# A change to a kernel

A Trainium2 kernel in Tile. Each change is traced through the code before it is run; then its result is given, and at the end why.

## The inputs

From the reference program:

~~~python
D_MODEL = 1024
BATCH = 1
SEQ = 1024
DEPTH = 2
F32 = jnp.float32
CTX_LEN = 256
GRID_W = 64
N_EVEN = (DEPTH + 1) // 2
N_ODD = DEPTH // 2
RMS_EPS = 1e-6
NEG_BIG = -1e30
F_MIN = 1e-30
A_WIDTH = D_MODEL
A_HEADS = 8
A_BLOCK = A_WIDTH // A_HEADS
A_CONV = 4
A_C = 8.0
B_HEADS = 16
B_KV_HEADS = 4
B_HEAD_DIM = 64
B_GROUP = B_HEADS // B_KV_HEADS
B_WIDTH = B_HEADS * B_HEAD_DIM
B_KV_WIDTH = B_KV_HEADS * B_HEAD_DIM
WINDOW = 128
ROPE_BASE = 10000.0
ATTN_SCALE = B_HEAD_DIM ** -0.5
C_EXPAND = 128
C_HEADS = D_MODEL // C_EXPAND
C_FDIM = C_HEADS * C_EXPAND
C_VDIM = D_MODEL
C_HEAD_V = C_VDIM // C_HEADS
C_CHUNK = 64
EVEN_IN = 2 * A_WIDTH + 2 * B_WIDTH + 2 * B_KV_WIDTH
EVEN_MIX = A_WIDTH + B_WIDTH
ODD_IN = 3 * C_FDIM + 2 * C_VDIM
kernel_name = 'hybrid_rglru_swa_hgrn2_dit'
_drawn_inputs = setup_inputs
def setup_inputs(seed: int = 0) -> dict:
    key = jax.random.key(seed)
    ks = jax.random.split(key, 24)
    D = D_MODEL
    def nrm(k, shape, s):
        return jax.random.normal(k, shape, F32) * s
    u = jax.random.uniform(ks[14], (N_EVEN, 2, A_WIDTH), F32, 0.9, 0.999)
    sig = u ** (1.0 / A_C)
    return {
        'x': nrm(ks[0], (BATCH, SEQ, D), 1.0),
        'c': nrm(ks[1], (BATCH, D), 1.0),
        'ctx': nrm(ks[2], (BATCH, CTX_LEN, D), 1.0),
        'c_ctx': nrm(ks[3], (D,), 1.0),
        'ada_w': nrm(ks[4], (DEPTH, D, 3 * D), 0.5 * D ** -0.5),
        'ada_b': nrm(ks[5], (DEPTH, 3 * D), 0.02),
        'norm_w': 1.0 + nrm(ks[6], (DEPTH, D), 0.05),
        'ev_w_in': nrm(ks[7], (N_EVEN, D, EVEN_IN), D ** -0.5),
        'ev_conv_w': nrm(ks[8], (N_EVEN, A_CONV, A_WIDTH), A_CONV ** -0.5),
        'ev_conv_b': nrm(ks[9], (N_EVEN, A_WIDTH), 0.02),
        'ev_rg_wx': nrm(ks[10], (N_EVEN, 2, A_HEADS, A_BLOCK, A_BLOCK), A_BLOCK ** -0.5),
        'ev_rg_bx': nrm(ks[11], (N_EVEN, 2, A_WIDTH), 0.02),
        'ev_rg_wa': nrm(ks[12], (N_EVEN, 2, A_HEADS, A_BLOCK, A_BLOCK), A_BLOCK ** -0.5),
        'ev_rg_ba': nrm(ks[13], (N_EVEN, 2, A_WIDTH), 0.02),
        'ev_rg_lambda': jnp.log(sig) - jnp.log1p(-sig),
        'ev_sink': nrm(ks[15], (N_EVEN, B_HEADS), 0.5),
        'ev_w_out': nrm(ks[16], (N_EVEN, EVEN_MIX, D), EVEN_MIX ** -0.5),
        'od_w_in': nrm(ks[17], (N_ODD, D, ODD_IN), D ** -0.5),
        'od_lb_raw': nrm(ks[18], (N_ODD, C_FDIM), 1.0),
        'od_gnorm_w': 1.0 + nrm(ks[19], (N_ODD, C_HEAD_V), 0.05),
        'od_w_out': nrm(ks[20], (N_ODD, C_VDIM, D), C_VDIM ** -0.5),
        'final_norm_w': 1.0 + nrm(ks[21], (D,), 0.05),
    }
def setup_inputs(seed=0):
    import zlib
    import numpy as np
    out = dict(_drawn_inputs(seed))
    spreads = {}
    factors = {'ctx': 2.708, 'ev_rg_bx': 8.0, 'ev_rg_ba': 39.859, 'ev_sink': 64.0, 'od_gnorm_w': 6.188}
    for name, (base, spread) in spreads.items():
        noise = np.random.default_rng([zlib.crc32(name.encode()), seed]).standard_normal(out[name].shape)
        drawn = base * np.exp(spread * noise) if base else spread * noise
        out[name] = __import__('jax').numpy.asarray(drawn.astype(out[name].dtype))
    for name, factor in factors.items():
        out[name] = (out[name] * factor).astype(out[name].dtype)
    return out
~~~

## The kernel

This version passes the check below. Parts that the changes do not touch are left out, as marked.

~~~python
from contextlib import ExitStack
import numpy as np
import concourse.bass as bass
import concourse.tile as tile
from concourse import mybir
from concourse._compat import with_exitstack
from concourse.masks import make_identity
F32 = mybir.dt.float32
F32R = mybir.dt.float32r
U8 = mybir.dt.uint8
AF = mybir.ActivationFunctionType
ALU = mybir.AluOpType
AX = mybir.AxisListType.X
PSUM = bass.MemoryType.PSUM
DRAM = bass.MemoryType.DRAM
D = 1024
NL = 1024
NX = 256
T = NL + NX
CHUNKS = [(0, 512), (512, 512), (1024, 256)]
W = 1284
CTX0 = 1028
# ... lines 23 to 29 left out
def backbone_kernel(ctx: ExitStack, tc: tile.TileContext, a: dict, out, dbg=None):
    nc = tc.nc
    dbg = dbg or {}
    V, S, G, PE, SY = nc.vector, nc.scalar, nc.gpsimd, nc.tensor, nc.sync
    def open_pool(name, bufs=1, **kw):
        st = ExitStack()
        return st.enter_context(tc.tile_pool(name=name, bufs=bufs, **kw)), st
    dram = ctx.enter_context(tc.tile_pool(name="dram", bufs=1, space=DRAM))
    ya_d = dram.tile([8, 128, T], F32, tag="ya_d", name="ya_d")
    gb_d = dram.tile([8, 128, T], F32, tag="gb_d", name="gb_d")
    q_d = dram.tile([4, 128, 4, T], F32, tag="q_d", name="q_d")
    k_d = dram.tile([4, 2, 64, T], F32, tag="k_d", name="k_d")
    h1_d = dram.tile([128, 8, NL], F32, tag="h1_d", name="h1_d")
    y_d = dram.tile([128, 8, NL], F32, tag="y_d", name="y_d")
    const = ctx.enter_context(tc.tile_pool(name="const", bufs=1))
    wp = ctx.enter_context(tc.tile_pool(name="wp", bufs=1))
    def ctile(shape, name, dt=F32):
        return const.tile(shape, dt, tag=name, name=name)
    def cload(name, shape, dt=F32):
        t = ctile(shape, "c_" + name, dt)
        SY.dma_start(t, a[name])
        return t
    def load_w(src, n=1024):
        raw = wp.tile([128, 1024], F32, tag="w_raw", name="w_raw", bufs=2)
        hi = wp.tile([128, 1024], F32R, tag="w_hi", name="w_hi", bufs=2)
        lo = wp.tile([128, 1024], F32R, tag="w_lo", name="w_lo", bufs=2)
        SY.dma_start(raw[:, :n], src)
        S.copy(hi[:, :n], raw[:, :n])
        G.tensor_tensor(out=lo[:, :n], in0=raw[:, :n], in1=hi.bitcast(F32)[:, :n], op=ALU.subtract)
        return hi, lo
    def mm3(ps, terms):
        n = len(terms) * 3
        i = 0
        for whi, wlo, xhi, xlo in terms:
            for l, r in ((whi, xhi), (whi, xlo), (wlo, xhi)):
                PE.matmul(ps, l, r, start=(i == 0), stop=(i == n - 1))
                i += 1
    eps_c = ctile([128, 1], "eps")
    V.memset(eps_c, EPS)
    tiny_c = ctile([128, 1], "tiny")
    V.memset(tiny_c, 1e-30)
    ones_m = ctile([128, 128], "ones_m")
# ... lines 72 to 82 stand in the diff
                               op0=ALU.add, op1=ALU.mult)
    def norm_rs(np_, psp, xin, n):
        sq = np_.tile([128, 8, n], F32, tag="n_sq", name="n_sq", padded_shape=[128, 8, 512])
        S.activation(sq, xin, AF.Square)
        ss = np_.tile([128, n], F32, tag="n_ss", name="n_ss", padded_shape=[128, 512])
        V.tensor_reduce(out=ss, in_=sq.rearrange("p k t -> p t k"), axis=AX, op=ALU.add)
        ps = psp.tile([128, 512], F32, tag="mm", name="n_ps", bufs=4)
        PE.matmul(ps[:, :n], ones_m, ss, start=True, stop=True)
        rs = np_.tile([128, n], F32, tag="n_rs", name="n_rs", padded_shape=[128, 512])
# ... lines 92 to 110 stand in the diff
    vp, vp_st = open_pool("vp")
# ... lines 112 to 137 stand in the diff
        ps = psp.tile([128, 512], F32, tag="mm", name="mm", bufs=4)
        whi, wlo = w
        mm3(ps[:, :n], [(whi[:, k * 128:k * 128 + 128], wlo[:, k * 128:k * 128 + 128],
                         u[c][0][:, k], u[c][1][:, k]) for k in range(8)])
        return ps[:, :n]
    rg, rg_st = open_pool("rg", side="right")
    convw = rg.tile([128, 32], F32, tag="convw", name="convw")
    convb = rg.tile([128, 8], F32, tag="convb", name="convb")
    rgb = rg.tile([128, 2, 2, 8], F32, tag="rgb", name="rgb")
    lam = rg.tile([128, 2, 8], F32, tag="lam", name="lam")
    for t_, n_ in ((convw, "convwT"), (convb, "convbT"), (rgb, "rgbT"), (lam, "lamT")):
        SY.dma_start(t_, a[n_])
    spos = rg.tile([128, 2, 8], F32, tag="spos", name="spos")
    sneg = rg.tile([128, 2, 8], F32, tag="sneg", name="sneg")
    l1 = rg.tile([128, 2, 8], F32, tag="l1", name="l1")
    l2 = rg.tile([128, 2, 8], F32, tag="l2", name="l2")
    l3 = rg.tile([128, 2, 8], F32, tag="l3", name="l3")
    V.tensor_scalar(out=l1, in0=lam, scalar1=-1.0, scalar2=None, op0=ALU.mult)
    V.tensor_tensor(out=l2, in0=l1, in1=lam, op=ALU.min)
    S.activation(l2, l2, AF.Exp)
    V.tensor_scalar(out=l3, in0=l2, scalar1=2.0, scalar2=None, op0=ALU.add)
    V.reciprocal(l3, l3)
    V.tensor_tensor(out=l2, in0=l2, in1=l3, op=ALU.mult)
    V.tensor_tensor(out=l3, in0=l2, in1=l2, op=ALU.mult)
    V.tensor_scalar(out=spos, in0=l3, scalar1=1.0 / 17, scalar2=None, op0=ALU.mult)
    for d_ in (15, 13, 11, 9, 7, 5, 3):
        V.scalar_tensor_tensor(out=spos, in0=spos, scalar=1.0 / d_, in1=l3, op0=ALU.add, op1=ALU.mult)
    V.scalar_tensor_tensor(out=spos, in0=spos, scalar=1.0, in1=l2, op0=ALU.add, op1=ALU.mult)
    V.tensor_scalar(out=l1, in0=l1, scalar1=0.0, scalar2=None, op0=ALU.max)
    V.scalar_tensor_tensor(out=spos, in0=spos, scalar=2.0, in1=l1, op0=ALU.mult, op1=ALU.add)
    V.tensor_scalar(out=sneg, in0=spos, scalar1=8.0, scalar2=None, op0=ALU.mult)
    V.tensor_scalar(out=spos, in0=spos, scalar1=-8.0, scalar2=None, op0=ALU.mult)
    xoff = [1, 513, 1029]
    goff = [0, 512, CTX0]
    for j in range(8):
        X = rg.tile([128, W + 3], F32, tag="X", name="X", bufs=2)
        V.memset(X[:, 0:1], 0.0)
        V.memset(X[:, 1025:1029], 0.0)
        V.memset(X[:, 1285:1287], 0.0)
        w = load_w(a["w0"][j])
        for c, (o, n) in enumerate(CHUNKS):
            ps = gemm_block(w, c, psA)
            S.copy(X[:, xoff[c]:xoff[c] + n], ps)
        gw = load_w(a["rgw"][j], 512)
        uc = rg.tile([128, W], F32, tag="uc", name="uc")
        V.tensor_scalar(out=uc, in0=X[:, 0:W], scalar1=convw[:, j * 4:j * 4 + 1],
                        scalar2=convb[:, j:j + 1], op0=ALU.mult, op1=ALU.add)
        for k in range(1, 4):
            V.scalar_tensor_tensor(out=uc, in0=X[:, k:k + W], scalar=convw[:, j * 4 + k:j * 4 + k + 1],
                                   in1=uc, op0=ALU.mult, op1=ALU.add)
        uh = rg.tile([128, W], F32R, tag="uh", name="uh")
        ul = rg.tile([128, W], F32R, tag="ul", name="ul")
        S.copy(uh, uc)
        V.tensor_tensor(out=ul, in0=uc, in1=uh.bitcast(F32), op=ALU.subtract)
        sga = rg.tile([128, T], F32, tag="sga", name="sga", bufs=2)
        w = load_w(a["w0"][8 + j])
        for c, (o, n) in enumerate(CHUNKS):
# ... lines 195 to 237 stand in the diff
    SY.dma_start(cosT, a["cosT"])
    SY.dma_start(sinT, a["sinT"])
    wv = [load_w(a["wv0"][i]) for i in range(2)]
    for tb in range(TB):
        c, o = (2, tb * 128 - 1024) if tb >= 8 else (tb // 4, (tb % 4) * 128)
        ps = psA.tile([128, 512], F32, tag="mm", name="mm_v", bufs=4)[:, :256]
        mm3(ps, [(u[c][0][:, k, o:o + 128], u[c][1][:, k, o:o + 128],
                  wv[k // 4][0][:, (k % 4) * 256:(k % 4) * 256 + 256],
                  wv[k // 4][1][:, (k % 4) * 256:(k % 4) * 256 + 256]) for k in range(8)])
        S.copy(v_sb[:, tb], ps)
# ... lines 248 to 265 stand in the diff
                V.tensor_tensor(out=t4, in0=po, in1=cosT[:, o:o + n], op=ALU.mult)
                V.tensor_tensor(out=t1, in0=t1, in1=t2, op=ALU.subtract)
# ... lines 268 to 316 stand in the diff
    psA_st.close()
    hp, hp_st = open_pool("hp", side="right")
    acc = []
    for c, (o, n) in enumerate(CHUNKS):
        t_ = hp.tile([128, 8, n], F32, tag=f"acc{c}", name=f"acc{c}")
        SY.dma_start(t_, a["hT"][:, o * 8:(o + n) * 8])
        acc.append(t_)
    at, at_st = open_pool("at")
    psB, psB_st = open_pool("psB", space=PSUM)
    mask = at.tile([128, 640], F32, tag="mask", name="mask")
    mask7 = at.tile([128, 512], F32, tag="mask7", name="mask7")
    SY.dma_start(mask, a["mask"])
    SY.dma_start(mask7, a["mask"][:, 0:512])
    V.memset(mask7[:, 256:384], 0.0)
# ... lines 331 to 343 stand in the diff
                                       in1=acc[c][:, m], op0=ALU.mult, op1=ALU.add)
    def ytiles():
        yh, yl = [], []
        for c, (o, n) in enumerate(CHUNKS):
            yh.append(at.tile([128, 2, n], F32R, tag=f"yh{c}", name=f"yh{c}", bufs=2))
            yl.append(at.tile([128, 2, n], F32R, tag=f"yl{c}", name=f"yl{c}", bufs=2))
        return yh, yl
    def attn_unit(kv, qt, qo, khh, kll, keys, msk, gb, go, ybuf):
        c0 = keys[0][2]
        c1 = keys[-1][2] + keys[-1][1]
        nk = c1 - c0
        mx = at.tile([128, 4], F32, tag="mx", name="mx", bufs=3)
        nm = at.tile([128, 4], F32, tag="nm", name="nm", bufs=3)
        es = at.tile([128, 4], F32, tag="es", name="es", bufs=3)
        dn = at.tile([128, 4], F32, tag="dn", name="dn", bufs=3)
        P = []
        for h in range(4):
            s = psB.tile([128, 1024], F32, tag="s", name="s", bufs=2)
            q_ = qt[:, h, qo:qo + 128]
# ... lines 363 to 369 stand in the diff
                S.copy(p[:, :nk], s[:, c0:c1])
            else:
                V.tensor_tensor_reduce(out=p[:, :nk], in0=s[:, c0:c1], in1=msk, scale=1.0, scalar=NEG,
                                       op0=ALU.add, op1=ALU.max, accum_out=mx[:, h:h + 1])
        V.scalar_tensor_tensor(out=nm, in0=mx, scalar=-0.125, in1=nsink[:, 4 * kv:4 * kv + 4],
                               op0=ALU.mult, op1=ALU.min)
        V.tensor_tensor(out=es, in0=nm, in1=nsink[:, 4 * kv:4 * kv + 4], op=ALU.subtract)
        S.activation(es, es, AF.Exp)
        for h in range(4):
            S.activation(P[h][:, :nk], P[h][:, :nk], AF.Exp, scale=0.125, bias=nm[:, h:h + 1],
                         accum_out=dn[:, h:h + 1])
        V.tensor_tensor(out=dn, in0=dn, in1=es, op=ALU.add)
        V.reciprocal(dn, dn)
        for h in range(4):
            V.tensor_scalar(out=P[h][:, :nk], in0=P[h][:, :nk], scalar1=dn[:, h:h + 1], scalar2=None,
                            op0=ALU.mult)
# ... lines 386 to 396 stand in the diff
            for half in range(2):
                PE.matmul(po[half * 64:half * 64 + 64], v_sb[:, kb, kv * 64:kv * 64 + 64],
# ... lines 399 to 415 stand in the diff
                    keys, msk = [(NL, 256, 0)], None
                else:
                    b = o // 128 + i
                    if b == 0:
                        keys, msk = [(0, 256, 256), (NL, 256, 512)], mask[:, 128:640]
                    elif b == 7:
                        keys, msk = [(768, 256, 256), (NL, 256, 512)], mask7
                    else:
                        keys, msk = [(b * 128 - 128, 384, 128), (NL, 256, 512)], mask
# ... lines 425 to 460 stand in the diff
    SY.dma_start(lm_f, a["lmask"])
    V.tensor_copy(lmask, lm_f)
    gnw = gl.tile([128, 1], F32, tag="gnw", name="gnw")
    SY.dma_start(gnw, a["gnw"])
    lbx = gl.tile([128, 8], F32, tag="lbx", name="lbx")
    SY.dma_start(lbx, a["lbT"])
    lb = gl.tile([128, 8], F32, tag="lb", name="lb")
    oml = gl.tile([128, 8], F32, tag="oml", name="oml")
    V.tensor_tensor(out=lbx, in0=lbx, in1=lbx, op=ALU.subtract)
    S.activation(lbx, lbx, AF.Exp)
    V.reciprocal(lb, lbx)
    V.tensor_tensor(out=lbx, in0=lbx, in1=lb, op=ALU.mult)
    V.tensor_tensor(out=lb, in0=lbx, in1=lbx, op=ALU.subtract)
    V.tensor_scalar(out=oml, in0=lb, scalar1=-1.0, scalar2=1.0, op0=ALU.mult, op1=ALU.add)
    for h in range(8):
        if h % 2 == 0:
            wv = [load_w(a["wv1"][h // 2, i]) for i in range(2)]
            Vt = []
            for tb in range(TB):
                c, o = (2, tb * 128 - 1024) if tb >= 8 else (tb // 4, (tb % 4) * 128)
                ps = psC.tile([128, 512], F32, tag="mm", name="mm_v", bufs=4)[:, :256]
# ... lines 482 to 488 stand in the diff
        F = gl.tile([128, 2, T], F32, tag="F", name="F")
        KK = gl.tile([128, 2, T], F32, tag="KK", name="KK", bufs=2)
        for d in range(2):
            w = load_w(a["w1"][h, d])
            for c, (o, n) in enumerate(CHUNKS):
                ps = gemm_block(w, c, psC)
                S.activation(F[:, d, o:o + n], ps, AF.Sigmoid)
                S.activation(KK[:, d, o:o + n], ps, AF.Sigmoid, scale=-1.0)
        q = gl.tile([128, NL], F32, tag="q", name="q")
        og = gl.tile([128, NL], F32, tag="og", name="og")
        for i_, dst in ((2, q), (3, og)):
            w = load_w(a["w1"][h, i_])
            for c in range(2):
                o, n = CHUNKS[c]
                ps = gemm_block(w, c, psC)
                S.activation(dst[:, o:o + n], ps, AF.Sigmoid)
                V.tensor_tensor(out=dst[:, o:o + n], in0=dst[:, o:o + n], in1=ps, op=ALU.mult)
        V.tensor_scalar(out=F, in0=F, scalar1=oml[:, h:h + 1], scalar2=lb[:, h:h + 1],
                        op0=ALU.mult, op1=ALU.add)
        V.tensor_scalar(out=F, in0=F, scalar1=F_MIN, scalar2=None, op0=ALU.max)
        V.tensor_scalar(out=KK, in0=KK, scalar1=oml[:, h:h + 1], scalar2=None, op0=ALU.mult)
        QQ = gl.tile([128, 2, NL], F32, tag="QQ", name="QQ")
        V.tensor_tensor(out=QQ, in0=q.unsqueeze(1).to_broadcast([128, 2, NL]),
                        in1=custom(F, T, [[-T, 2], [1, NL]]), op=ALU.mult)
        AP_ = gl.tile([128, 8, 32], F32, tag="AP", name="AP")
        AT = gl.tile([128, 8, 128], F32, tag="AT", name="AT")
        lv = psC.tile([128, 8, 32], F32, tag="lv", name="lv", bufs=1, padded_shape=[128, 16, 32])
        for i in range(32):
            c, r = i // 4, i % 4
            for d in range(2):
                PE.matmul(lv[32 * r:32 * r + 32, c], KK[:, d, i * 32:i * 32 + 32], q[:, i * 32:i * 32 + 32],
                          start=(d == 0), stop=(d == 1))
        V.tensor_copy(AP_, lv)
        tot, nb = F, T
        for j in range(7):
            hb = 1 << j
            if j < 5:
                KC = gl.tile([128, NL], F32, tag="KC", name="KC")
                S.copy(KC.rearrange("p (b e i) -> p b e i", e=2, i=hb),
                       custom(KK, 0, [[2 * hb, NL // (2 * hb)], [T + hb, 2], [1, hb]]))
# ... lines 529 to 538 left out
            elif j == 5:
                lv = psC.tile([128, 8, 32], F32, tag="lv", name="lv", bufs=1, padded_shape=[128, 16, 32])
                for i in range(32):
                    c, r = i // 4, i % 4
                    t_ = i ^ 1
# ... lines 544 to 547 left out
            else:
                lv = psC.tile([128, 8, 64], F32, tag="lv", name="lv", bufs=1)
                for c in range(8):
                    for s_ in range(2):
                        t_ = 1 - s_
# ... lines 553 to 564 left out
            tot, nb = nt, nb // 2
# ... lines 566 to 590 left out
        for half in range(2):
# ... lines 592 to 606 left out
            pt = psC.tile([128, 4, 128], F32, tag="st", name="pt", bufs=2)
# ... lines 608 to 618 left out
    NA = 6
    ya_, yb_, h2 = [], [], []
    for c in range(2):
        o, n = CHUNKS[c]
        t_ = fp.tile([128, 8, n], F32, tag=f"h2{c}", name=f"h2{c}")
        SY.dma_start(t_, h1_d[:, :, o:o + n])
        h2.append(t_)
    def load_y(c, k0, k1, tag):
        o, n = CHUNKS[c]
        k = k1 - k0
        r_ = fp.tile([128, k, n], F32, tag="yr" + tag, name="yr")
        hi = fp.tile([128, k, n], F32R, tag=f"yhi{c}{tag}", name="yhi")
        lo = fp.tile([128, k, n], F32R, tag=f"ylo{c}{tag}", name="ylo")
        SY.dma_start(r_, y_d[:, k0:k1, o:o + n])
        S.copy(hi, r_)
        V.tensor_tensor(out=lo, in0=r_, in1=hi.bitcast(F32), op=ALU.subtract)
        return hi, lo
    ya_ = [load_y(c, 0, NA, "a") for c in range(2)]
    for m in range(8):
        w = load_w(a["wo1m"][m], NA * 128)
        for c in range(2):
            ps = psC.tile([128, 512], F32, tag="mm", name="mm_o", bufs=4)
            mm3(ps, [(w[0][:, k * 128:k * 128 + 128], w[1][:, k * 128:k * 128 + 128],
                      ya_[c][0][:, k], ya_[c][1][:, k]) for k in range(NA)])
            V.scalar_tensor_tensor(out=h2[c][:, m], in0=ps, scalar=mods[:, 1, 16 + m, 0:1],
                                   in1=h2[c][:, m], op0=ALU.mult, op1=ALU.add)
    ws = [load_w(a["wo1k"][i]) for i in range(8 - NA)]
    for c in range(2):
        o, n = CHUNKS[c]
        yb_ = load_y(c, NA, 8, "b")
        for m in range(8):
            ps = psC.tile([128, 512], F32, tag="mm", name="mm_o", bufs=4)
            mm3(ps, [(ws[k][0][:, m * 128:m * 128 + 128], ws[k][1][:, m * 128:m * 128 + 128],
                      yb_[0][:, k], yb_[1][:, k]) for k in range(8 - NA)])
            V.scalar_tensor_tensor(out=h2[c][:, m], in0=ps, scalar=mods[:, 1, 16 + m, 0:1],
                                   in1=h2[c][:, m], op0=ALU.mult, op1=ALU.add)
        rs = norm_rs(fp, psC, h2[c], n)
        for m in range(8):
            V.scalar_tensor_tensor(out=h2[c][:, m], in0=h2[c][:, m], scalar=fnw[:, m:m + 1], in1=rs,
                                   op0=ALU.mult, op1=ALU.mult)
        SY.dma_start(out[:, :, o:o + n], h2[c])
    fp_st.close()
    psC_st.close()
def layout(x, c, ctx, c_ctx, ada_w, ada_b, norm_w, ev_w_in, ev_conv_w, ev_conv_b, ev_rg_wx,
           ev_rg_bx, ev_rg_wa, ev_rg_ba, ev_rg_lambda, ev_sink, ev_w_out, od_w_in, od_lb_raw,
           od_gnorm_w, od_w_out, final_norm_w):
    def cols(v):
        return v.reshape(-1, 128).T
    h = np.concatenate([x[0], ctx[0]], axis=0).T.reshape(8, 128, T)
# ... lines 668 to 683 stand in the diff
    ev = np.arange(0, 64, 2)
    for base, heads in [(1024, range(4))] + [(2560, range(4 * g, 4 * g + 4)) for g in range(4)]:
        for p in range(2):
            ids.append(np.concatenate([base + hh * 64 + ev + p for hh in heads]))
    ids += [3584 + np.arange(j * 128, j * 128 + 128) for j in range(8)]
    r["w0"] = np.stack([wblock(wi, i) for i in ids])
    r["wv0"] = np.stack([wblock(wi[i * 512:i * 512 + 512], np.arange(1280, 1536)) for i in range(2)])
    r["convwT"] = ev_conv_w[0].reshape(4, 8, 128).transpose(2, 1, 0).reshape(128, 32)
    r["convbT"] = cols(ev_conv_b[0])
    r["rgw"] = np.stack([ev_rg_wx[0], ev_rg_wa[0]], axis=1).transpose(2, 3, 0, 1, 4).reshape(8, 128, 512)
    r["rgbT"] = np.stack([ev_rg_bx[0], ev_rg_ba[0]], axis=0).reshape(2, 2, 8, 128).transpose(3, 0, 1, 2)
    r["lamT"] = ev_rg_lambda[0].reshape(2, 8, 128).transpose(2, 0, 1)
    r["sink"] = ev_sink
    r["wo0"] = ev_w_out[0].reshape(16, 128, D)
    pos = np.arange(NL)
    inv = (np.float32(10000.0) ** (-np.arange(0, 32, 2, dtype=np.float32) / np.float32(32))).astype(np.float32)
    ang = np.concatenate([(pos // 64).astype(np.float32)[:, None] * inv,
                          (pos % 64).astype(np.float32)[:, None] * inv], axis=-1).astype(np.float64)
    r["cosT"] = np.tile(np.cos(ang).astype(np.float32).T, (4, 1))
    r["sinT"] = np.tile(np.sin(ang).astype(np.float32).T, (4, 1))
    i = np.arange(128)
    m = np.zeros((128, 640), np.float32)
    m[:, 0:128][i[None, :] < i[:, None]] = NEG
# ... lines 707 to 709 left out
    r["w1"] = np.stack([np.stack([wblock(w1, b + hh * 128 + np.arange(128)) for b in (0, 1024, 3072, 4096)])
                        for hh in range(8)])
    r["wv1"] = np.stack([np.stack([wblock(w1[i * 512:i * 512 + 512], 2048 + g * 256 + np.arange(256))
                                   for i in range(2)]) for g in range(4)])
    r["lbT"] = cols(od_lb_raw)
    r["gnw"] = od_gnorm_w.reshape(128, 1)
    wo = od_w_out[0]
    r["wo1m"] = np.stack([wblock(wo[:768], b * 128 + np.arange(128)) for b in range(8)])
    r["wo1k"] = wo[768:].reshape(2, 128, D)
    x_ = (i[:, None] % 32) ^ (np.arange(256)[None, :] % 32)
    r["lmask"] = np.stack([(x_ >> j) == 1 for j in range(5)], axis=1).astype(np.float32)
    return {k: np.ascontiguousarray(v) for k, v in r.items()}
# ... lines 722 to 735 left out
~~~

## The check

Each version is built for the chip and then run in the instruction-level simulator with its race detector on. The run must end, and the outputs must be finite and agree with the reference within bounds. A version can fail by a data race, a semaphore race, a deadlock, NaN or inf, wrong values, a read of memory that it has not written, or a refusal by the build. The simulator fills memory that was never written with NaN and refuses most reads of bytes that still belong to an earlier tile. Tile gives a tile its slot at its first write; tiles of one tag take their slots in the order in which the code first writes them, while other ready work may be reordered; a deadlock over slots is found when the kernel is built.

## Change 1, to the kernel above

~~~diff
--- before.py
+++ after.py
@@ -72,11 +72,30 @@
     V.memset(ones_m, 1.0 / D)
     ident = ctile([128, 128], "ident")
     make_identity(nc, ident)
-    cc = cload("cT", [128, 8, 2])
+    cc = ctile([128, 8, 32], "cc")
     adab = cload("adabT", [128, 48])
     normw = cload("normwT", [128, 16])
     mods = ctile([128, 2, 24, 2], "mods")
     amul = ctile([128, 2, 8, 2], "amul")
+    def ada_mod(wpool, psp, l, m0, nb):
+        ng = nb // 4
+        ps = psp.tile([128, 512], F32, tag="mm", name="ps_m", bufs=4)
+        for k in range(8):
+            wt = wpool.tile([128, nb * 128], F32, tag="ada", name="ada")
+            SY.dma_start(wt, a["ada_w"][l, k * 128:k * 128 + 128, m0 * 128:(m0 + nb) * 128])
+            for g in range(ng):
+                PE.matmul(ps[32 * g:32 * g + 32], cc[:, k], wt[:, g * 512:g * 512 + 512],
+                          start=(k == 0), stop=(k == 7))
+        p_ = 32 * ng
+        row = wpool.tile([128, 512], F32, tag="adar", name="adar")
+        S.copy(row[:p_], ps[:p_])
+        pc = psp.tile([128, 4, 128], F32, tag="mm", name="ps_c", bufs=4)
+        for b in range(4):
+            PE.transpose(pc[:, b, 0:p_], row[:p_, b * 128:b * 128 + 128], ident[:p_, :p_])
+        V.tensor_tensor(out=mods[:, l, m0:m0 + nb].rearrange("p (g b) c -> p g b c", b=4),
+                        in0=pc[:, :, 0:p_].rearrange("p b (g x) -> p g b x", x=32)[:, :, :, 0:2],
+                        in1=adab[:, l * 24 + m0:l * 24 + m0 + nb].rearrange("p (g b) -> p g b", b=4)
+                        .unsqueeze(3).to_broadcast([128, ng, 4, 2]), op=ALU.add)
     def ada_mul(l):
         nw = normw[:, l * 8:l * 8 + 8].unsqueeze(2).to_broadcast([128, 8, 2])
         V.scalar_tensor_tensor(out=amul[:, l], in0=mods[:, l, 8:16, :], scalar=1.0, in1=nw,
@@ -92,19 +111,21 @@
         S.activation(rs, ps[:, :n], AF.Sqrt, bias=eps_c)
         V.reciprocal(rs, rs)
         return rs
-    def make_u(up, np_, psp, xin, c, l):
+    def norm_x(np_, psp, xin, n):
+        rs = norm_rs(np_, psp, xin, n)
+        for k in range(8):
+            (G if k % 2 else V).tensor_tensor(out=xin[:, k], in0=xin[:, k], in1=rs, op=ALU.mult)
+        return xin
+    def make_u(up, xn, c, l):
         n = CHUNKS[c][1]
         cond = 1 if c == 2 else 0
-        rs = norm_rs(np_, psp, xin, n)
         hi = up.tile([128, 8, n], F32R, tag=f"u_hi{c}", name=f"u_hi{c}")
         lo = up.tile([128, 8, n], F32R, tag=f"u_lo{c}", name=f"u_lo{c}")
-        un = np_.tile([128, 8, n], F32, tag="n_sq", name="n_un", padded_shape=[128, 8, 512])
         for k in range(8):
-            V.tensor_tensor(out=un[:, k], in0=xin[:, k], in1=rs, op=ALU.mult)
-            S.activation(un[:, k], un[:, k], AF.Identity, scale=amul[:, l, k, cond:cond + 1],
+            S.activation(xn[:, k], xn[:, k], AF.Identity, scale=amul[:, l, k, cond:cond + 1],
                          bias=mods[:, l, k, cond:cond + 1])
-            V.tensor_copy(hi[:, k], un[:, k])
-            (V if k % 2 else G).tensor_tensor(out=lo[:, k], in0=un[:, k], in1=hi[:, k].bitcast(F32),
+            V.tensor_copy(hi[:, k], xn[:, k])
+            (V if k % 2 else G).tensor_tensor(out=lo[:, k], in0=xn[:, k], in1=hi[:, k].bitcast(F32),
                                               op=ALU.subtract)
         return hi, lo
     psA, psA_st = open_pool("psA", space=PSUM)
@@ -112,26 +133,29 @@
     v_sb = vp.tile([128, TB, 256], F32, tag="v_sb", name="v_sb")
     up, up_st = open_pool("u0")
     p0, p0_st = open_pool("p0", side="right")
-    xin = []
-    for c, (o, n) in enumerate(CHUNKS):
-        x_t = p0.tile([128, 8, n], F32, tag=f"xin{c}", name=f"xin{c}")
-        xin.append(x_t)
+    xin = [None] * 3
+    for c in (2, 0, 1):
+        o, n = CHUNKS[c]
+        xin[c] = p0.tile([128, 8, n], F32, tag=f"xin{c}", name=f"xin{c}")
+    SY.dma_start(xin[2], a["hT"][:, 8192:10240])
     SY.dma_start(xin[0], a["hT"][:, 0:4096])
+    craw = p0.tile([128, 8, 2], F32, tag="craw", name="craw")
+    SY.dma_start(craw, a["cT"])
     sig = p0.tile([128, 8, 2], F32, tag="sig", name="sig")
-    S.activation(sig, cc, AF.Sigmoid)
-    V.tensor_tensor(out=cc, in0=cc, in1=sig, op=ALU.mult)
-    ps_m = psA.tile([128, 512], F32, tag="mm", name="ps_m", bufs=4)
-    for b in range(16):
-        wt = p0.tile([128, 8, 128], F32, tag="ada", name="ada", bufs=4)
-        SY.dma_start(wt, a["ada0"][b])
-        for k in range(8):
-            PE.matmul(ps_m[:, 2 * b:2 * b + 2], wt[:, k], cc[:, k], start=(k == 0), stop=(k == 7))
-    V.tensor_tensor(out=mods[:, 0, 0:16], in0=ps_m[:, 0:32].rearrange("p (b c) -> p b c", c=2),
-                    in1=adab[:, 0:16].unsqueeze(2).to_broadcast([128, 16, 2]), op=ALU.add)
+    S.activation(sig, craw, AF.Sigmoid)
+    V.memset(cc, 0.0)
+    V.tensor_tensor(out=cc[:, :, 0:2], in0=craw, in1=sig, op=ALU.mult)
+    apool, apool_st = open_pool("apool", bufs=2, side="right")
+    for c in (2, 0):
+        norm_x(p0, psA, xin[c], CHUNKS[c][1])
+    ada_mod(apool, psA, 0, 0, 16)
+    SY.dma_start(xin[1], a["hT"][:, 4096:8192])
+    apool_st.close()
     ada_mul(0)
-    SY.dma_start(xin[1], a["hT"][:, 4096:8192])
-    SY.dma_start(xin[2], a["hT"][:, 8192:10240])
-    u = [make_u(up, p0, psA, xin[c], c, 0) for c in range(3)]
+    u = [None] * 3
+    u[2] = make_u(up, xin[2], 2, 0)
+    u[0] = make_u(up, xin[0], 0, 0)
+    u[1] = make_u(up, norm_x(p0, psA, xin[1], 512), 1, 0)
     p0_st.close()
     def gemm_block(w, c, psp):
         n = CHUNKS[c][1]
@@ -195,43 +219,53 @@
             ps = gemm_block(w, c, psA)
             S.activation(sga[:, o:o + n], ps, AF.Sigmoid)
             V.tensor_tensor(out=sga[:, o:o + n], in0=sga[:, o:o + n], in1=ps, op=ALU.mult)
-        R = rg.tile([128, 2, W], F32, tag="R", name="R")
-        I = rg.tile([128, 2, W], F32, tag="I", name="I")
-        A = rg.tile([128, 2, W], F32, tag="A", name="A")
+        ys = []
         for d in range(2):
+            R = rg.tile([128, W], F32, tag="R", name="R", bufs=2)
+            I = rg.tile([128, W], F32, tag="I", name="I", bufs=2)
+            A = rg.tile([128, W], F32, tag="A", name="A", bufs=2)
+            M = rg.tile([128, W], F32, tag="M", name="M", bufs=2)
             for g_, dst in ((1, R), (0, I)):
                 m = (d * 2 + g_) * 128
                 for o, n in ((0, 512), (512, 512), (1024, 260)):
                     ps = psA.tile([128, 512], F32, tag="gate", name="gate", bufs=3)
                     mm3(ps[:, :n], [(gw[0][:, m:m + 128], gw[1][:, m:m + 128],
                                      uh[:, o:o + n], ul[:, o:o + n])])
-                    S.activation(dst[:, d, o:o + n], ps[:, :n], AF.Sigmoid,
-                                 bias=rgb[:, g_, d, j:j + 1])
-        for d in range(2):
-            S.activation(A[:, d], R[:, d], AF.Exp, scale=spos[:, d, j:j + 1])
-            S.activation(R[:, d], R[:, d], AF.Tanh, scale=sneg[:, d, j:j + 1])
-        V.tensor_tensor(out=I, in0=I, in1=uc.unsqueeze(1).to_broadcast([128, 2, W]), op=ALU.mult)
-        M = rg.tile([128, 2, W], F32, tag="M", name="M")
-        S.activation(M, A, AF.Square)
-        V.scalar_tensor_tensor(out=R, in0=M, scalar=1.0, in1=R, op0=ALU.add, op1=ALU.mult)
-        S.activation(R, R, AF.Sqrt, bias=tiny_c)
-        V.tensor_tensor(out=I, in0=I, in1=R, op=ALU.mult)
-        yf, yb_ = M[:, 0], M[:, 1]
-        V.tensor_tensor_scan(out=yf[:, CTX0:W], data0=A[:, 0, CTX0:W], data1=I[:, 0, CTX0:W],
-                             initial=0.0, op0=ALU.mult, op1=ALU.add)
-        V.tensor_tensor_scan(out=yf[:, 0:NL], data0=A[:, 0, 0:NL], data1=I[:, 0, 0:NL],
-                             initial=yf[:, W - 1:W], op0=ALU.mult, op1=ALU.add)
-        V.tensor_tensor_scan(out=yb_[:, CTX0:W][:, ::-1], data0=A[:, 1, CTX0:W][:, ::-1],
-                             data1=I[:, 1, CTX0:W][:, ::-1], initial=0.0, op0=ALU.mult, op1=ALU.add)
-        V.tensor_tensor_scan(out=yb_[:, 0:NL][:, ::-1], data0=A[:, 1, 0:NL][:, ::-1],
-                             data1=I[:, 1, 0:NL][:, ::-1], initial=yb_[:, CTX0:CTX0 + 1],
-                             op0=ALU.mult, op1=ALU.add)
+                    S.activation(dst[:, o:o + n], ps[:, :n], AF.Sigmoid, bias=rgb[:, g_, d, j:j + 1])
+            G.tensor_tensor(out=I, in0=I, in1=uc, op=ALU.mult)
+            S.activation(A, R, AF.Exp, scale=spos[:, d, j:j + 1])
+            S.activation(R, R, AF.Tanh, scale=sneg[:, d, j:j + 1])
+            S.activation(M, A, AF.Square)
+            V.scalar_tensor_tensor(out=R, in0=M, scalar=1.0, in1=R, op0=ALU.add, op1=ALU.mult)
+            S.activation(R, R, AF.Sqrt, bias=tiny_c)
+            V.tensor_tensor(out=I, in0=I, in1=R, op=ALU.mult)
+            if d == 0:
+                V.tensor_tensor_scan(out=M[:, CTX0:W], data0=A[:, CTX0:W], data1=I[:, CTX0:W],
+                                     initial=0.0, op0=ALU.mult, op1=ALU.add)
+                V.tensor_tensor_scan(out=M[:, 0:NL], data0=A[:, 0:NL], data1=I[:, 0:NL],
+                                     initial=M[:, W - 1:W], op0=ALU.mult, op1=ALU.add)
+            else:
+                V.tensor_tensor_scan(out=M[:, CTX0:W][:, ::-1], data0=A[:, CTX0:W][:, ::-1],
+                                     data1=I[:, CTX0:W][:, ::-1], initial=0.0, op0=ALU.mult, op1=ALU.add)
+                V.tensor_tensor_scan(out=M[:, 0:NL][:, ::-1], data0=A[:, 0:NL][:, ::-1],
+                                     data1=I[:, 0:NL][:, ::-1], initial=M[:, CTX0:CTX0 + 1],
+                                     op0=ALU.mult, op1=ALU.add)
+            ys.append(M)
+        yf, yb_ = ys
         V.tensor_tensor(out=yf[:, 0:NL], in0=yf[:, 0:NL], in1=yb_[:, 0:NL], op=ALU.add)
         V.tensor_tensor(out=yf[:, CTX0:W], in0=yf[:, CTX0:W], in1=yb_[:, CTX0:W], op=ALU.add)
         V.tensor_tensor(out=sga[:, 0:NL], in0=sga[:, 0:NL], in1=yf[:, 0:NL], op=ALU.mult)
         V.tensor_tensor(out=sga[:, NL:T], in0=sga[:, NL:T], in1=yf[:, CTX0:W], op=ALU.mult)
         SY.dma_start(ya_d[j], sga)
+        w = load_w(a["w0"][26 + j])
+        sg = rg.tile([128, T], F32, tag="sga", name="sgb", bufs=2)
+        for c, (o, n) in enumerate(CHUNKS):
+            ps = gemm_block(w, c, psA)
+            S.activation(sg[:, o:o + n], ps, AF.Sigmoid)
+            V.tensor_tensor(out=sg[:, o:o + n], in0=sg[:, o:o + n], in1=ps, op=ALU.mult)
+        SY.dma_start(gb_d[j], sg)
     rg_st.close()
+    at0, at0_st = open_pool("at0", side="right")
     rp, rp_st = open_pool("rp", side="right")
     cosT = rp.tile([128, NL], F32, tag="cosT", name="cosT")
     sinT = rp.tile([128, NL], F32, tag="sinT", name="sinT")
@@ -248,18 +282,16 @@
     def rope_pair(src_e, src_o, store):
         we = load_w(src_e)
         wo = load_w(src_o)
-        oh = [rp.tile([128, T], F32R, tag=f"oh{p}", name=f"oh{p}", bufs=2) for p in range(2)]
-        ol = [rp.tile([128, T], F32R, tag=f"ol{p}", name=f"ol{p}", bufs=2) for p in range(2)]
         for c, (o, n) in enumerate(CHUNKS):
             pe = gemm_block(we, c, psA)
             po = gemm_block(wo, c, psA)
             if c == 2:
                 r = [pe, po]
             else:
-                t1 = rp.tile([128, 512], F32, tag="t1", name="t1", bufs=2)
-                t2 = rp.tile([128, 512], F32, tag="t2", name="t2", bufs=2)
-                t3 = rp.tile([128, 512], F32, tag="t3", name="t3", bufs=2)
-                t4 = rp.tile([128, 512], F32, tag="t4", name="t4", bufs=2)
+                t1 = rp.tile([128, 512], F32, tag="t1", name="t1")
+                t2 = rp.tile([128, 512], F32, tag="t2", name="t2")
+                t3 = rp.tile([128, 512], F32, tag="t3", name="t3")
+                t4 = rp.tile([128, 512], F32, tag="t4", name="t4")
                 V.tensor_tensor(out=t1, in0=pe, in1=cosT[:, o:o + n], op=ALU.mult)
                 V.tensor_tensor(out=t3, in0=pe, in1=sinT[:, o:o + n], op=ALU.mult)
                 V.tensor_tensor(out=t2, in0=po, in1=sinT[:, o:o + n], op=ALU.mult)
@@ -268,49 +300,25 @@
                 V.tensor_tensor(out=t3, in0=t3, in1=t4, op=ALU.add)
                 r = [t1, t3]
             for p in range(2):
-                S.copy(oh[p][:, o:o + n], r[p])
-                V.tensor_tensor(out=ol[p][:, o:o + n], in0=r[p], in1=oh[p][:, o:o + n].bitcast(F32),
-                                op=ALU.subtract)
-        for p in range(2):
-            store(p, oh[p], ol[p])
-    def store_k(p, hi, lo):
+                oh = rp.tile([128, n], F32R, tag="oh", name="oh", bufs=4, padded_shape=[128, 512])
+                ol = rp.tile([128, n], F32R, tag="ol", name="ol", bufs=4, padded_shape=[128, 512])
+                S.copy(oh, r[p])
+                V.tensor_tensor(out=ol, in0=r[p], in1=oh.bitcast(F32), op=ALU.subtract)
+                store(p, o, n, oh, ol)
+    def store_k(p, o, n, hi, lo):
         for x, t_ in ((0, hi), (1, lo)):
-            SY.dma_start(k_d[:, x, p * 32:p * 32 + 32, :], t_.bitcast(F32))
+            SY.dma_start(k_d[:, x, p * 32:p * 32 + 32, o:o + n], t_.bitcast(F32))
     rope_pair(a["w0"][16], a["w0"][17], store_k)
     for kv in range(4):
-        def store_q(p, hi, lo):
+        def store_q(p, o, n, hi, lo):
             for x, t_ in ((0, hi), (1, lo)):
-                SY.dma_start(q_d[kv, x * 64 + p * 32:x * 64 + p * 32 + 32].rearrange("i h t -> h i t"), t_.bitcast(F32))
+                SY.dma_start(q_d[kv, x * 64 + p * 32:x * 64 + p * 32 + 32, :, o:o + n]
+                             .rearrange("i h t -> h i t"), t_.bitcast(F32))
         rope_pair(a["w0"][18 + 2 * kv], a["w0"][19 + 2 * kv], store_q)
-    for j in range(8):
-        w = load_w(a["w0"][26 + j])
-        sg = rp.tile([128, T], F32, tag="sgb", name="sgb", bufs=2)
-        for c, (o, n) in enumerate(CHUNKS):
-            ps = gemm_block(w, c, psA)
-            S.activation(sg[:, o:o + n], ps, AF.Sigmoid)
-            V.tensor_tensor(out=sg[:, o:o + n], in0=sg[:, o:o + n], in1=ps, op=ALU.mult)
-        SY.dma_start(gb_d[j], sg)
-    rp_st.close()
-    rp, rp_st = open_pool("mp", side="right")
-    cbc = rp.tile([128, 2, 1024], F32, tag="cbc", name="cbc")
-    sbc = rp.tile([128, 2, 1024], F32, tag="sbc", name="sbc")
-    SY.dma_start(cbc, a["crow"].rearrange("a d -> (a d)").partition_broadcast(128))
-    S.activation(sbc, cbc, AF.Sigmoid)
-    V.tensor_tensor(out=cbc, in0=cbc, in1=sbc, op=ALU.mult)
-    mraw = rp.tile([128, 32, 2], F32, tag="mraw", name="mraw")
-    V.memset(mraw, 0.0)
-    for b in range(32):
-        wt = rp.tile([128, 1024], F32, tag="adat", name="adat", bufs=2)
-        SY.dma_start(wt, a["adaT"][b])
-        for cond in range(2):
-            if b >= 24 and cond == 1:
-                continue
-            V.tensor_tensor_reduce(out=sbc[:, 0], in0=wt, in1=cbc[:, cond], scale=1.0, scalar=0.0,
-                                   op0=ALU.mult, op1=ALU.add, accum_out=mraw[:, b, cond:cond + 1])
-    V.tensor_tensor(out=mods[:, 0, 16:24], in0=mraw[:, 0:8],
-                    in1=adab[:, 16:24].unsqueeze(2).to_broadcast([128, 8, 2]), op=ALU.add)
-    V.tensor_tensor(out=mods[:, 1], in0=mraw[:, 8:32],
-                    in1=adab[:, 24:48].unsqueeze(2).to_broadcast([128, 24, 2]), op=ALU.add)
+    ada_mod(rp, psA, 0, 16, 8)
+    ada_mod(rp, psA, 1, 0, 8)
+    ada_mod(rp, psA, 1, 8, 8)
+    ada_mod(rp, psA, 1, 16, 8)
     ada_mul(1)
     rp_st.close()
     up_st.close()
@@ -331,13 +339,13 @@
     nsink = at.tile([128, 16], F32, tag="nsink", name="nsink")
     SY.dma_start(nsink, a["sink"].rearrange("a h -> (a h)").partition_broadcast(128))
     V.tensor_scalar(out=nsink, in0=nsink, scalar1=-1.0, scalar2=None, op0=ALU.mult)
-    def out_proj(wsrc, k0, yh, yl, cs):
+    def out_proj(psp, wsrc, k0, yh, yl, cs, tag, bufs):
         ws = [load_w(wsrc[k0 + i]) for i in range(2)]
         for c in cs:
             n = CHUNKS[c][1]
             cond = 1 if c == 2 else 0
             for m in range(8):
-                ps = psB.tile([128, 512], F32, tag="mmo", name="mmo", bufs=1)[:, :n]
+                ps = psp.tile([128, 512], F32, tag=tag, name="mmo", bufs=bufs)[:, :n]
                 mm3(ps, [(ws[i][0][:, m * 128:m * 128 + 128], ws[i][1][:, m * 128:m * 128 + 128],
                           yh[c][:, i], yl[c][:, i]) for i in range(2)])
                 V.scalar_tensor_tensor(out=acc[c][:, m], in0=ps, scalar=mods[:, 0, 16 + m, cond:cond + 1],
@@ -363,7 +371,7 @@
             for t0, n, col in keys:
                 PE.matmul(s[:, col:col + n], q_, khh[:, t0:t0 + n], start=True, stop=False)
                 PE.matmul(s[:, col:col + n], q_, kll[:, t0:t0 + n], start=False, stop=True)
-            p = at.tile([128, 640], F32, tag="p", name="p", bufs=6)
+            p = at.tile([128, 640], F32, tag="p", name="p", bufs=10)
             P.append(p)
             if msk is None:
                 V.tensor_reduce(out=mx[:, h:h + 1], in_=s[:, c0:c1], axis=AX, op=ALU.max)
@@ -386,11 +394,11 @@
         po = psB.tile([128, 2, 128], F32, tag="pv", name="pv", bufs=1, padded_shape=[128, 2, 256])
         blocks = [(t0 + i * 128) // 128 for t0, n, _ in keys for i in range(n // 128)]
         for i, kb in enumerate(blocks):
-            pt = psB.tile([128, 4, 128], F32, tag="t", name="t", bufs=2)
+            pt = psB.tile([128, 4, 128], F32, tag="t", name="t", bufs=1)
             for h in range(4):
                 PE.transpose(pt[:, h], P[h][:, i * 128:i * 128 + 128], ident)
-            ptc = at.tile([128, 4, 128], F32, tag="pt", name="pt", bufs=6)
-            if i % 3 == 2:
+            ptc = at.tile([128, 4, 128], F32, tag="pt", name="pt", bufs=8)
+            if i % 5 == 4:
                 V.tensor_copy(ptc, pt)
             else:
                 S.copy(ptc, pt)
@@ -399,17 +407,28 @@
                           ptc.rearrange("p (a b) t -> p b a t", b=2)[:, half],
                           start=(i == 0), stop=(i == len(blocks) - 1))
         V.tensor_tensor(out=ybuf[:, :, go:go + 128], in0=po, in1=gb[:, :, go:go + 128], op=ALU.mult)
+    def load_ya(g):
+        ah, al = ytiles()
+        for c, (o, n) in enumerate(CHUNKS):
+            yr = at0.tile([128, 2, n], F32, tag="gbt", name="yr", bufs=2, padded_shape=[128, 2, 512])
+            SY.dma_start(yr, ya_d[2 * g:2 * g + 2, :, o:o + n].rearrange("b p t -> p b t"))
+            S.copy(ah[c], yr)
+            G.tensor_tensor(out=al[c], in0=yr, in1=ah[c].bitcast(F32), op=ALU.subtract)
+        return ah, al
+    fill = {0: ["A0", "A1"], 1: ["A2", "B0"], 2: ["A3", "B1"], 3: ["B2"]}
+    yB = []
     for kv in range(4):
-        khh = at.tile([128, T], F32R, tag="khh", name="khh", bufs=1)
-        kll = at.tile([128, T], F32R, tag="kll", name="kll", bufs=1)
+        khh = at0.tile([128, T], F32R, tag="khh", name="khh")
+        kll = at0.tile([128, T], F32R, tag="kll", name="kll")
         for half in range(2):
             G.dma_start(khh[half * 64:half * 64 + 64], k_d[kv, 0].bitcast(F32R))
             G.dma_start(kll[half * 64:half * 64 + 64], k_d[kv, 1].bitcast(F32R))
         yh, yl = ytiles()
+        yB.append((yh, yl))
         for c, (o, n) in enumerate(CHUNKS):
-            qt = at.tile([128, 4, n], F32R, tag="qt", name="qt", bufs=2, padded_shape=[128, 4, 512])
+            qt = at0.tile([128, 4, n], F32R, tag="qt", name="qt", bufs=2, padded_shape=[128, 4, 512])
             G.dma_start(qt, q_d[kv, :, :, o:o + n].bitcast(F32R))
-            gb = at.tile([128, 2, n], F32, tag="gbt", name="gbt", bufs=2, padded_shape=[128, 2, 512])
+            gb = at0.tile([128, 2, n], F32, tag="gbt", name="gbt", bufs=2, padded_shape=[128, 2, 512])
             SY.dma_start(gb, gb_d[2 * kv:2 * kv + 2, :, o:o + n].rearrange("b p t -> p b t"))
             for i in range(n // 128):
                 if c == 2:
@@ -425,36 +444,26 @@
                 attn_unit(kv, qt, i * 128, khh, kll, keys, msk, gb, i * 128, gb)
             S.copy(yh[c], gb)
             G.tensor_tensor(out=yl[c], in0=gb, in1=yh[c].bitcast(F32), op=ALU.subtract)
-        ah, al = ytiles()
-        for c, (o, n) in enumerate(CHUNKS):
-            yr = at.tile([128, 2, n], F32, tag="gbt", name="yr", bufs=2, padded_shape=[128, 2, 512])
-            SY.dma_start(yr, ya_d[2 * kv:2 * kv + 2, :, o:o + n].rearrange("b p t -> p b t"))
-            S.copy(ah[c], yr)
-            G.tensor_tensor(out=al[c], in0=yr, in1=ah[c].bitcast(F32), op=ALU.subtract)
-        out_proj(a["wo0"], 2 * kv, ah, al, range(3))
-        out_proj(a["wo0"], 8 + 2 * kv, yh, yl, range(3))
+        for f in fill[kv]:
+            g = int(f[1])
+            if f[0] == "A":
+                ah, al = load_ya(g)
+                out_proj(psB, a["wo0"], 2 * g, ah, al, range(3), "mmo", 2)
+            else:
+                out_proj(psB, a["wo0"], 8 + 2 * g, *yB[g], range(3), "mmo", 2)
+    psB_st.close()
+    psC, psC_st = open_pool("psC", space=PSUM)
+    out_proj(psC, a["wo0"], 14, *yB[3], range(3), "mm", 4)
     at_st.close()
     vp_st.close()
-    psB_st.close()
-    for k_ in list(dbg):
-        if k_ == "u0hi":
-            pass
-    if "h1" in dbg:
-        for c, (o, n) in enumerate(CHUNKS):
-            SY.dma_start(dbg["h1"][:, :, o:o + n], acc[c])
-    if "mods" in dbg:
-        SY.dma_start(dbg["mods"], mods)
-    for k_, t_ in (("ya", ya_d), ("gb", gb_d)):
-        if k_ in dbg:
-            SY.dma_start(dbg[k_], t_)
-    psC, psC_st = open_pool("psC", space=PSUM)
     up, up_st = open_pool("u1")
     np1, np1_st = open_pool("np1")
     for c in range(2):
         SY.dma_start(h1_d[:, :, c * 512:c * 512 + 512], acc[c])
-    u = [make_u(up, np1, psC, acc[c], c, 1) for c in range(3)]
+    u = [make_u(up, norm_x(np1, psC, acc[c], CHUNKS[c][1]), c, 1) for c in range(3)]
     np1_st.close()
     hp_st.close()
+    at0_st.close()
     gl, gl_st = open_pool("gl", side="right")
     lmask = gl.tile([128, 5, 256], U8, tag="lmask", name="lmask")
     lm_f = gl.tile([128, 5, 256], F32, tag="F", name="lm_f", padded_shape=[128, 10, 256])
@@ -482,7 +491,7 @@
                 mm3(ps, [(u[c][0][:, k, o:o + 128], u[c][1][:, k, o:o + 128],
                           wv[k // 4][0][:, (k % 4) * 256:(k % 4) * 256 + 256],
                           wv[k // 4][1][:, (k % 4) * 256:(k % 4) * 256 + 256]) for k in range(8)])
-                vt = gl.tile([128, 256], F32, tag="vt", name="vt", bufs=14)
+                vt = gl.tile([128, 256], F32, tag="vt", name="vt", bufs=13)
                 S.copy(vt, ps)
                 Vt.append(vt)
         ve = (h % 2) * 128
@@ -668,16 +677,13 @@
     r = {}
     r["hT"] = np.concatenate([h[:, :, o:o + n].transpose(1, 0, 2).reshape(128, 8 * n) for o, n in CHUNKS], axis=1)
     r["cT"] = np.stack([c[0].reshape(8, 128).T, c_ctx.reshape(8, 128).T], axis=2)
-    r["crow"] = np.stack([c[0], c_ctx], axis=0)
+    r["ada_w"] = ada_w
     r["adabT"] = cols(ada_b)
     r["normwT"] = cols(norm_w)
     r["fnw"] = cols(final_norm_w)
     def wblock(w, ids):
         k = w.shape[0] // 128
         return w[:, ids].reshape(k, 128, len(ids)).transpose(1, 0, 2).reshape(128, -1)
-    r["ada0"] = np.stack([wblock(ada_w[0], np.arange(b * 128, b * 128 + 128)) for b in range(16)])
-    at = ada_w.transpose(0, 2, 1).reshape(48, 128, D)
-    r["adaT"] = np.concatenate([at[16:24], at[24:48]])
     wi = ev_w_in[0]
     ids = [np.arange(j * 128, j * 128 + 128) for j in range(8)]
     ids += [1536 + np.arange(j * 128, j * 128 + 128) for j in range(8)]
~~~

### Trace

Step 1. Hunks in diff order.
- Const: `cc` becomes [128,8,32]. New `ada_mod` uses psum tag "mm" and pool tags "ada" and "adar".
- `make_u` splits into `norm_x` (in place on `xin`) and `make_u`, which no longer allocates `n_un`.
- p0: chunk order becomes 2, 0, 1; `craw` is added and `apool` opens on the right side.
- rg: R, I, A, M become per-direction [128,W] tiles with bufs=2. The gb projection moves here under tag "sga". `at0` opens before `rp`.
- rope: oh and ol become per-chunk tiles with bufs=4, and stores go per chunk into k_d and q_d.
- The mp block is removed and four `ada_mod` calls on `rp` replace it.
- `out_proj` takes a pool, tag and bufs. "p" goes to 10, "t" to 1, "pt" to 8.
- Attention: khh, kll, qt and gbt move to `at0`. A `fill` table places the projections, and `yB` keeps each head group's y tiles. psB closes before psC opens.
- "vt" goes from 14 to 13. In `layout`, `ada_w` replaces `crow`, `ada0` and `adaT`.

Step 2. Is `ada_mod` correct? For nb=16, ng=4: `ps[32 * g:32 * g + 32]` starts at 0, 32, 64, 96, with stationary `cc[:, k]` (128x32) and moving 512 columns, which is one bank. Each g opens a group with start at k=0 in its own quadrant. The Trainium skill's PSUM page says groups in different quadrants of one bank are independent, so no start clears another's bits. After `V.memset(cc, 0.0)` all 32 columns are written, so every partition of `ps[:p_]` is defined. The transpose gives pc[x, b, 32g+c] = row[32g+c, 128b+x], which is block m0+4g+b. The mods view "p (g b) c" has the same order, and adab is indexed `l * 24 + m0`. For nb=8, p_=64 and only 0:64 is read. The tensor_tensor has one PSUM input. Values close.

Step 3. Are all mods columns written? l=0 gets 0..15 and 16..23; l=1 gets 0..7, 8..15, 16..23. `ada_mul(0)` reads 8..15 after the first call; `ada_mul(1)` follows the last. Complete.

Step 4. Does `norm_x` run on data that is loaded? xin[2] and xin[0] are loaded before the loop over (2, 0), and xin[1] before its own call. The square is read by `norm_rs` before the in-place multiply, and Tile tracks that. GpSimd gets only SBUF operands (`xin[:, k]`, `rs`). For layer 1, `h1_d` stores read `acc[c]` before it is overwritten in place, a tracked dependence.

Step 5. rg: does bufs=2 suffice? Per j, d=0 and d=1 take two slots of each tag. yb_ holds its M slot until the adds into yf, and yf holds its own until the sga products; the next j's M tiles wait for those, which need nothing later. "sga" alternates between sga and sg. The gap columns 1024..1027 are computed from zeroed X columns. Closed.

Step 6. Rope: each (c,p) takes one oh and one ol, stored to `o:o + n`; three chunks cover 0..1279 of k_d and q_d. t1..t4 with bufs=1 are read by the copies, the subtracts and the add before reuse. No later work is needed to free them.

Step 7. Space. At attention: const about 2.9 KB, wp 24576, vp 10240, at 88000 (yh/yl 40960, p 25600, pt 16384, masks and small tiles), at0 34816, hp 40960. About 201.5 KB against about 212,800 bytes. At u1/np1: 81920+20480+24576+2880+34816+40960 = 205632, which leaves about 7,200. In gl, cc adds 960 bytes and vt gives back 1024. The pool stack is last in, first out on each side.

Step 8. PSUM: s takes 2x2 banks, mmo 2, pv 1, t 1; that is 8. The sum fits.

Step 9. Do the y tiles have slots for the new `fill` order? The allocation, untouched by the diff, is `yh.append(at.tile([128, 2, n], F32R, tag=f"yh{c}", name=f"yh{c}", bufs=2))`: two slots for each of yh0, yh1, yh2, and the same for yl. B and A tiles share these tags. Follow yh0 by first write.
- kv=0: `S.copy(yh[c], gb)` writes B0, slot 0. B0 stays in `yB`, and its reader is "B0" in `fill[1]`.
- `fill[0]` "A0": `S.copy(ah[c], yr)` takes slot 1; its out_proj reads it and frees slot 1.
- "A1": slot 1 again, freed after its out_proj.
- kv=1: B1 takes slot 1. Its reader is "B1" in `fill[2]`.
- `fill[1]` is `["A2", "B0"]`. A2's first write needs a slot, but slot 0 holds B0 and slot 1 holds B1.

Step 10. Can B0's projection be moved ahead to free slot 0? "B0" calls out_proj after "A2". Its accumulators carry tag "mmo", the tag of A2's accumulators, and tiles of one tag are first written in code order. So B0's first mmo write comes after all 24 of A2's mmo tiles are first written. The A2 matmuls that write them read `yh[c][:, i]` of A2, which has no slot. The weights show the same: "w_hi" has two slots, A2's two `load_w` results precede B0's, and those slots are freed only by A2's matmuls. Both paths force A2 before B0.

Step 11. The cycle: A2's copy waits for B0's release; that release waits for B0's matmuls; those wait for A2's matmuls; those wait for A2's copy. B1 cannot free the other slot, as its projection is later still under the same tags. No schedule avoids this, since every edge is a slot, a tag order or a tracked dependence.

Step 12. Remaining places. `fill[2]` `["A3", "B1"]` would meet the same shape, with B1 and B2 held. The ten "p" tiles serve four per unit. "t" with one slot only serialises transposes against copies. "vt" at 13 exceeds the ten held per head pair. The left-out wrapper must pass `ada_w` under its name; those lines are not printed.

Step 13. Weighing. Operands, shapes and space closed in steps 2 to 8, so no refusal ahead of scheduling shows in the printed lines. The slot cycle at `fill[1]` is certain on every schedule and is found when the kernel is built, before any value is compared. The forecast is a deadlock over the yh/yl slots.

Verdict before the run: it deadlocks (chance of passing: 4 in 100).

### Result

The version deadlocked.

~~~text
DeadlockException: Deadlock detected!
Tile w_raw_8370 (needed by I-8373, InstDMACopy from kernel.py::56) is waiting for a slot of tag 'w_raw' (without tag= or offset=, a tile's tag is its name) of pool 'wp' (bufs=2); all of that tag's slots are held by w_raw_7278, w_raw_7284.
Tile w_hi_7279 (needed by I-7282, InstTensorCopy from kernel.py::57) is waiting for a slot of tag 'w_hi' (without tag= or offset=, a tile's tag is its name) of pool 'wp' (bufs=2); all of that tag's slots are held by w_hi_7075, w_hi_7081.
Tile yh0_7056 (needed by I-7064, InstTensorCopy from kernel.py::415) is waiting for a slot of tag 'yh0' (without tag= or offset=, a tile's tag is its name) of pool 'at' (bufs=2); all of that tag's slots are held by yh0_4878, yh0_6192.
Tile khh_8778 (needed by I-8780, InstDMACopy from kernel.py::424) is waiting for a slot of tag 'khh' (without tag= or offset=, a tile's tag is its name) of pool 'at0' (bufs=1); all of that tag's slots are held by khh_7482.
Tile kll_8779 (needed by I-8781, InstDMACopy from kernel.py::425) is waiting for a slot of tag 'kll' (without tag= or offset=, a tile's tag is its name) of pool 'at0' (bufs=1); all of that tag's slots are held by kll_7483.
Tile yr_7070 (needed by I-7071, InstDMACopy from kernel.py::414) is waiting for a slot of tag 'gbt' of pool 'at0' (bufs=2); all of that tag's slots are held by yr_7062, yr_7066.
Tile yh1_7058 (needed by I-7068, InstTensorCopy from kernel.py::415) is waiting for a slot of tag 'yh1' (without tag= or offset=, a tile's tag is its name) of pool 'at' (bufs=2); all of that tag's slots are held by yh1_4880, yh1_6194.
Tile pv_7626 (needed by I-7634, InstMatmult from kernel.py::406) is waiting for a slot of tag 'pv' (without tag= or offset=, a tile's tag is its name) of pool 'psB' (bufs=1); all of that tag's slots are held by pv_7543.
[cut]
~~~

## Trying a fix

Steps 9 to 11 found it: `yh0_7056` is A2's tile, `yh0_4878` and `yh0_6192` are B0's and B1's, and `w_hi_7075` and `w_hi_7081` are A2's weights. Each B must precede its A in `fill[1]` and `fill[2]`; the message is cut.

~~~diff
--- before.py
+++ after.py
@@ -416,5 +416,5 @@
             G.tensor_tensor(out=al[c], in0=yr, in1=ah[c].bitcast(F32), op=ALU.subtract)
         return ah, al
-    fill = {0: ["A0", "A1"], 1: ["A2", "B0"], 2: ["A3", "B1"], 3: ["B2"]}
+    fill = {0: ["A0", "A1"], 1: ["B0", "A2"], 2: ["B1", "A3"], 3: ["B2"]}
     yB = []
     for kv in range(4):
~~~

B0's projection now frees its y slots before A2's first write, and A2's projection frees them for B2. B1 and A3 repeat this, and B3 follows A3, so two sets suffice. No bytes are added, where a third buffer would add 20480 to step 7's 201.5 KB and overflow. Only the order of the additions into `acc` changes. A space or value fault that the deadlock hid remains the risk, and weighs little. Chance of passing: 87 in 100.

The patched version passed the check.

The run confirms that two y sets suffice for the patched order (it was not run on a chip), and no second fault showed. The patch cures the fault and adds no order beyond what the slots need. It gives up only A2 and A3 as work placed ahead of the B0 and B1 projections. The swap in `fill[2]` was not run apart from the one in `fill[1]`. The other entries of `fill` need no mend.

## Why change 1 failed

The rule that decides the case is a stated Tile rule: a tag has `bufs` slots, its tiles are first written in code order, and a slot is free only after the last use of the tile that holds it.

Before the change, each trip of the `kv` loop projected both its A and its B tiles, so no B tile outlived its trip and two slots per tag were enough.

On a chip. The build stops while the instructions are being ordered, so no program exists and nothing reaches a chip.

The trace in hindsight. The forecast was right: steps 9 to 11 decided it. The message confirms the yh0 and w_hi halves; it prints no "mmo" entry in the part shown. One remark in step 5 is false: of the gap columns, only 1025 is computed from zeroed X columns alone, since 1024 also reads the last latent column `X[:, 1024]`, and 1026 and 1027 also read context columns from 1029 on. The scans and the products after them skip the gap, so nothing rests on that remark. Recounted: 24 mmo tiles for A2, 205632 bytes in step 7 with about 7,200 left, 8 PSUM banks in step 8.

Step 12 named a second case, `["A3", "B1"]`; the patched version does not have it, since it orders "B1" before "A3". The pass of the patched version, which differs from the failing one only in `fill`, also settles, for the simulator, the doubts on ada_mod, space, banks and the left-out wrapper.

To carry over. When a change makes a tile live longer, count per tag the tiles whose last use is still to come at each later first write against `bufs`. Then check that the use that frees a slot comes in code order before the write that needs it, or, if it comes later, that nothing, be it data, a slot or a tag order (here "mmo" and "w_hi"), makes it wait for that write.
